# A change to a kernel

A Trainium2 kernel in raw Bass. Each change is traced through the code before it is run; then its result is given, and at the end why.

## The inputs

From the reference program:

~~~python
D_MODEL = 2048
BATCH = 1
SEQ = 512
DEPTH = 1
PLE_DIM = 256
ATT_HEADS = 16
ATT_HD = 64
ATT_W = ATT_HEADS * ATT_HD
ROT_DIM = ATT_HD // 4
ROPE_THETA = 500000.0
DILATION_CFG = ((128, 1), (512, 4), (2048, 16))
HG_HEADS = 8
HG_DK = 128
HG_DV = 128
HG_W = HG_HEADS * HG_DV
HG_F = HG_HEADS * HG_DK
HG_CHUNK = 64
MIX_W = ATT_W + HG_W
SPLITS = (ATT_W, ATT_W, ATT_W, ATT_W,
          HG_F, HG_F, HG_F, HG_W, HG_W)
IN_W = sum(SPLITS)
SPLIT_IDX = [int(i) for i in np.cumsum(SPLITS)[:-1]]
EPS = 1e-6
NEG = -1e30
DEPTH_2 = 2
HEAD_DIM = 128
RET_HEADS = 6
RET_W = RET_HEADS * HEAD_DIM
RET_CHUNK = 128
DIFF_HEADS = 4
DIFF_QK = HEAD_DIM // 2
DIFF_W = DIFF_HEADS * HEAD_DIM
Q_BLOCK = 128
LRU_W = 768
LRU_BLOCKS = 8
LRU_BW = LRU_W // LRU_BLOCKS
CONV_W = 4
LRU_C = 8.0
D_MIX = RET_W + DIFF_W + LRU_W
SPLIT_SIZES = (RET_W, RET_W, RET_W, RET_W,
               DIFF_W, DIFF_W, DIFF_W, DIFF_W,
               LRU_W, LRU_W)
D_IN = sum(SPLIT_SIZES)
def setup_inputs(seed=0):
    out = dict(first_inputs(seed))
    for name, value in second_inputs(seed + 1).items():
        if name != "x":
            out[name + "_2"] = value
    return out
def setup_inputs(seed=0):
    import zlib
    import numpy as np
    out = dict(_drawn_inputs(seed))
    spreads = {}
    factors = {'lb_fwd': 8.0,
     'lb_bwd': 8.0,
     'diff_lambda_k1_2': 2.853,
     'diff_subln_g_2': 3.597,
     'lru_ba_2': 64.0,
     'lru_bx_2': 63.673,
     'lru_conv_b_2': 3.939}
    for name, (base, spread) in spreads.items():
        noise = np.random.default_rng([zlib.crc32(name.encode()), seed]).standard_normal(out[name].shape)
        drawn = base * np.exp(spread * noise) if base else spread * noise
        out[name] = __import__('jax').numpy.asarray(drawn.astype(out[name].dtype))
    for name, factor in factors.items():
        out[name] = (out[name] * factor).astype(out[name].dtype)
    return out
~~~

## The kernel

This version passes the check below. Parts that the changes do not touch are left out, as marked.

~~~python
from contextlib import ExitStack
import numpy as np
import concourse.bass as bass
from concourse import mybir
F32 = mybir.dt.float32
F32R = mybir.dt.float32r
U8 = mybir.dt.uint8
I32 = mybir.dt.int32
ACT = mybir.ActivationFunctionType
ALU = mybir.AluOpType
AX = mybir.AxisListType
P = 128
S = 512
D = 2048
KT = D // P
EPS = 1e-6
NEG = -1e30
ROWS = 36
E_ROW = 16
X_ROW = 14
# ... lines 21 to 27 stand in the diff
HG_HEADS = 8
PAIRS = 8
LAYERS = 2
RET_HEADS, DIF_HEADS, LRU_TILES = 6, 4, 6
LRU_BW = 96
T_PP, T_HGG, T_HG, T_ATT, T_OUT, T_PG, T_L2 = 0, 2, 10, 42, 74, 90, 106
# ... lines 34 to 37 left out
G2_PRE, G2_POST, G2_SUB, CONV_W, CONV_B, BA, BX, LAM = 0, 16, 32, 33, 57, 63, 69, 75
PAR2 = 81
C_INV, C_EPS, C_LAM = 0, 3, 4
CST = 8
LRU_PAIRS = [(a, b) for b in range(LRU_TILES) for a in range(LRU_TILES)
# ... lines 43 to 49 stand in the diff
                 values={4: 0, 7: 1, 11: 2, 15: 3}, turn_late={0: 3}, values_late={0: 2, 2: 3}, last=2, out=3, v_copy=2)
class Tile:
    def __init__(self, c, *terms):
        self.c, self.terms = c, terms
    def plus(self, n):
        return Tile(self.c + n, *self.terms)
    def times(self, k, add=0):
        v = self.c * k + add
        for m, i in self.terms:
            v = i * (m * k) + v
        return v
    def pair(self):
        v = self.c // 2
        for m, i in self.terms:
            v = i * (m // 2) + v
        return v
    @property
    def odd(self):
        return self.c % 2
def build(nc, wt, xT, pT, pos1, pos2, par1, par2, dlam, gw, cst, idn, masks, bias, dec, cmask, out):
    ctx = ExitStack()
    with ctx:
        sems = {}
        def sb(name, shape, dt=F32):
            return ctx.enter_context(nc.sbuf_tensor(name, shape, dt))
        def sem(name):
            if name not in sems:
                sems[name] = ctx.enter_context(nc.semaphore(name))
            return sems[name]
# ... lines 79 to 85 left out
        MIX = sb("mixed", [P, KT, S])
        W = sb("work", [P, ROWS, S])
# ... lines 88 to 90 left out
        MSK = sb("level_masks", [P, 8, P], U8)
        ONES = sb("ones", [P, P])
        IDN = sb("identity", [P, P])
# ... lines 94 to 98 left out
        SM = sb("small", [P, 64])
        PRIME = sb("prime", [1, len(REUSE_SIGNALS) + 1])
        Z = [ctx.enter_context(nc.psum_tensor(f"z{i}", [P, S], F32)) for i in range(2)]
        SC = [ctx.enter_context(nc.psum_tensor(f"scores{i}", [P, S], F32)) for i in range(2)]
        TP = [ctx.enter_context(nc.psum_tensor(f"turned{i}", [P, S], F32)) for i in range(2)]
        OB = ctx.enter_context(nc.psum_tensor("o_bank", [P, S], F32))
        VB = ctx.enter_context(nc.psum_tensor("v_bank", [P, S], F32))
        def row(r, n=1):
            return W[:, r, :] if n == 1 else W[:, r:r + n, :]
        def view(r, off, dims):
            a = W[:]
            return bass.AP(a.tensor, r * S + off, [a.ap[0]] + dims)
        H = 0
        E = E_ROW
# ... lines 113 to 119 stand in the diff
        CTR, STR, CTD, STD, CM, DEC = 29, 30, 31, 32, 33, 34
        NRO = 8
        RA = [0, S, 2 * S - P, 3 * S - 3 * P]
        LTB, LR, LI, LA = 3, 5, 6, 7
        GW, XC = 9, 16
        SPARE = {2: SC[0], 3: SC[1]}
        PG_BANK = {2: SC[0], 3: SC[1]}
        LX_BANK = {2: SC[0], 3: SC[1], 4: TP[0], 5: TP[1]}
# ... lines 128 to 133 left out
        FIRST = {1: [Z[0], Z[1]], 2: [Z[0], VB]}
# ... lines 135 to 137 left out
        def _(sp):
            def load(t):
                sp.dma_start(RAW[:, t.odd, :], wt[t.times(1)]).then_inc(sem("w_raw1" if t.odd else "w_raw0"), 16)
# ... lines 141 to 197 left out
        def _(pe):
            def quarter(t, q, gen=None, spare=None, behind=2):
                bank = Z[t.odd] if spare is None else spare
# ... lines 201 to 204 left out
                        pe.wait_ge(sem("z_free"), t.times(1, 1 - T_HGG - behind))
                pe.wait_ge(sem("l_ready"), t.times(4, q + 1))
                for k in range(4 * q, 4 * q + 4):
                    if gen is not None:
                        pe.wait_ge(sem("u_ready"), gen * 16 + k + 1)
                    for n, (w, u) in enumerate(((WH, UH), (WH, UL), (WL, UH))):
                        mm = pe.matmul(bank[:], w[:, k, :], u[:, k, :], start=(k == 0 and n == 0),
                                       stop=(k == KT - 1 and n == 2))
                mm.then_inc(sem("w_free"), 1)
            def three_tiles(t, gen):
                pe.wait_ge(sem("z_free"), t.times(1, -T_HGG))
                for q in range(4):
                    pe.wait_ge(sem("l_ready"), t.times(4, 8 + q + 1))
                    for k in range(4 * q, 4 * q + 4):
# ... lines 219 to 222 left out
                        for x, bank in enumerate((Z[0], Z[1], SC[0])):
                            for n, (w, u) in enumerate(((hi, UH), (hi, UL), (lo, UH))):
                                mm = pe.matmul(bank[:], w[x], u[:, k, :], start=(k == 0 and n == 0),
                                               stop=(k == KT - 1 and n == 2))
                    mm.then_inc(sem("w_free"), 3)
            def pair_step(t, k, gen, block=1):
                q = k // 4
                if k == 0:
                    pe.wait_ge(sem("z_free"), t.times(1, -T_HGG if block == 1 else -T_HGG - 1))
# ... lines 232 to 237 left out
                for x in range(2):
                    for n, (w, u) in enumerate(((hi, UH), (hi, UL), (lo, UH))):
                        mm = pe.matmul(FIRST[block][x][:], w[x], u[:, k, :], start=(k == 0 and n == 0),
                                       stop=(k == KT - 1 and n == 2))
                if k % 4 == 3:
                    mm.then_inc(sem("w_free"), 2)
# ... lines 244 to 246 left out
            def third_tiles(t):
                for s in range(2):
                    for q in range(4):
                        quarter(t.plus(2 + s), q, spare=None if s else OUT_BANK)
            def sum_rows(src, bank, wait, done):
                pe.wait_ge(*wait)
                pe.matmul(bank[:], ONES[:], src, start=True, stop=True).then_inc(sem(done), 1)
            def sum_rows_last(n):
                pe.wait_ge(sem("sq_used"), PRIMED + n + 15)
                pe.matmul(OB[:], ONES[:], row(ACC), start=True, stop=False)
                pe.wait_ge(sem("sq_ready"), n + 16)
                pe.matmul(OB[:], ONES[:], row(SQ1), start=False, stop=True).then_inc(sem("sq_used"), 1)
            def turn_v(src, wait, done, bank=TP[0]):
                pe.wait_ge(*wait)
# ... lines 261 to 308 stand in the diff
                    mm.then_inc(sem("hav_done"), 1)
                if p == 14:
                    sum_rows(row(HSQ), TP[1], (sem("hsq_ready"), j + 1), "hss_done")
            def att_scores(j, a):
                for hd in range(2):
                    u = 2 * a + hd
                    pe.wait_ge(sem("sm_done"), PRIMED + j * 8 + max(u - 1, 0))
                    o = 64 * hd
                    pe.matmul(SC[hd][:], row(QT)[o:o + 64, a * P:(a + 1) * P], row(KTR)[o:o + 64, :],
                              start=True, stop=True).then_inc(sem("s_done"), 1)
            def att_values(j, a, bank=OB):
                if a == 0:
                    pe.wait_ge(sem("vn_ready"), j + 1)
                    if bank is OB:
                        pe.wait_ge(sem("att_done"), PRIMED + j)
                for hd in range(2):
                    pe.wait_ge(sem(f"pte{hd}"), PRIMED + j * 4 + a + 1)
                for c in range(4):
                    for hd in range(2):
                        mm = pe.matmul(bank[64 * hd:64 * hd + 64, a * P:(a + 1) * P],
                                       row(VN)[:, c * P + 64 * hd:c * P + 64 * hd + 64],
                                       row(PT + hd)[:, c * P:(c + 1) * P], start=(c == 0), stop=(c == 3))
                mm.then_inc(sem("av_done"), 1)
            def att_turn(j, a):
                for hd in range(2):
                    pe.wait_ge(sem("p_ready"), j * 8 + 2 * a + hd + 1)
                    pe.wait_ge(sem(f"pte{hd}"), PRIMED + j * 4 + a)
                    for c in range(4):
                        mm = pe.transpose(TP[hd][:, c * P:(c + 1) * P], row(PRB + hd)[:, c * P:(c + 1) * P], IDN[:])
                    mm.then_inc(sem("pt_done"), 1)
# ... lines 339 to 353 left out
            def ret_work(j, p, b):
# ... lines 355 to 363 left out
                if p == 6:
# ... lines 365 to 367 left out
                    for c in range(4):
                        mm = pe.matmul(OB[:, c * P:S], row(VN)[:, c * P:(c + 1) * P], view(0, RA[c], [[1, S - c * P]]),
# ... lines 370 to 373 left out
                if p == 9:
                    pe.wait_ge(sem("ra_ready"), PRIMED + j * 4 + 4)
                    for g in range(2):
                        use = [n for n, (x, y) in enumerate(LRU_PAIRS) if y == b]
                        for n in use:
                            mm = pe.matmul(SC[g][:], view(GW, (g * NG + n) * P, [[1, P]]), row(XC + LRU_PAIRS[n][0]),
# ... lines 380 to 388 left out
            def dif_values(j, a):
# ... lines 390 to 393 left out
                for c in range(a + 1):
                    mm = pe.matmul(OB[:, a * P:(a + 1) * P], row(VN)[:, c * P:(c + 1) * P],
                                   row(PT)[:, c * P:(c + 1) * P], start=(c == 0), stop=(c == a))
                mm.then_inc(sem("dav_done"), 1)
            def dif_turn(j, a):
                pe.wait_ge(sem("dp_ready"), j * 4 + a + 1)
                pe.wait_ge(sem("dpte"), PRIMED + j * 4 + a)
                for c in range(a + 1):
                    mm = pe.transpose(TP[0][:, c * P:(c + 1) * P], row(PRB)[:, c * P:(c + 1) * P], IDN[:])
# ... lines 403 to 422 left out
            def step(t, work=None, j=None, between={}, behind=(2, 2, 2, 2), **kw):
                for p in range(16):
                    s, q = divmod(p, 4)
                    if t is not None:
                        quarter(t.plus(s), q, behind=behind[s])
                    if work is not None:
                        WORK[work](j, p, **kw)
                    if p in between:
                        between[p]()
# ... lines 432 to 515 left out
        def _(act):
            def high(t, q, taken=None):
                n = t.plus(1)
                act.wait_ge(sem("w_raw1" if n.odd else "w_raw0"), n.pair() * 16 + 16)
                act.wait_ge(sem("w_free"), t.times(4, q + 1) if taken is None else taken)
# ... lines 521 to 528 left out
            def copy(dst, src, done=None, **kw):
                i = act.activation(dst, src, ACT.Copy, **kw)
                if done:
                    i.then_inc(sem(done), 1)
            def inv_root(bank, dst, width, wait, done, out=None):
                act.wait_ge(*wait)
# ... lines 535 to 572 stand in the diff
                if p == 14:
                    act.wait_ge(sem("hg_done"), PRIMED + j)
                    inv_root(TP[1], row(HRO), P, (sem("hss_done"), j + 1), "hro_ready")
            def att_turned(j, a):
                act.wait_ge(sem("pt_done"), PRIMED + j * 8 + 2 * a + 1)
                act.wait_ge(sem("av_done"), PRIMED + j * 4 + a)
                copy(row(PT), TP[0][:], "pte0")
            def att_work(j, p, late=None, at=GROUPED):
                if p in at["softmax"]:
                    a = at["softmax"][p]
                    for hd in range(2):
                        u = 2 * a + hd
                        act.wait_ge(sem("sm_done"), PRIMED + j * 8 + u + 1)
                        act.wait_ge(sem("pt_done"), PRIMED + j * 8 + max(u - 1, 0))
# ... lines 587 to 590 left out
                if p == at["v_copy"]:
                    act.wait_ge(sem("av_done"), PRIMED + j * 4)
# ... lines 593 to 596 left out
            def ret_work(j, p, load=None, b=None, cl=None):
                if p == 9:
                    if cl is not None:
                        act.wait_ge(sem("cl_ready"), cl)
                    for g in range(2):
                        act.wait_ge(sem("gate_done"), j * 2 + g + 1)
                        act.wait_ge(sem("scan_done"), PRIMED + j)
                        act.activation(row(LR + g), SC[g][:], ACT.Exp, bias=SM[:, 32 + 6 * g + b:33 + 6 * g + b],
                                       scale=-1.0).then_inc(sem("gate_read"), 1)
# ... lines 606 to 636 left out
            def dif_root(j):
                inv_root(TP[1], row(NRO), P, (sem("dss_done"), j + 1), "dro_ready")
            def dif_work(j, p, late=None):
                at = GROUPED
                if p in at["softmax"]:
                    a = at["softmax"][p]
                    w = (a + 1) * P
                    for hd in range(2):
# ... lines 645 to 647 left out
                        act.activation(row(PRB + hd)[:, 0:w], row(SMR + hd)[:, 0:w], ACT.Exp, bias=SM[:, hd:hd + 1],
                                       scale=-1.0, accum_out=SM[:, 2 + hd:3 + hd]).then_inc(sem("dexp_done"), 1)
# ... lines 650 to 653 left out
                if p == at["v_copy"]:
                    act.wait_ge(sem("dav_done"), PRIMED + j * 4)
                    act.wait_ge(sem("dv_turned"), j + 1)
                    copy(row(VN), VB[:], "dvn_ready")
                if p in at["turn"]:
                    dif_turned(j, at["turn"][p])
# ... lines 660 to 666 stand in the diff
                        for n in range(4 if q == 0 else 0):
                            high_apart(t.plus(4), n, 0, XV)
                    elif t is not None:
# ... lines 670 to 679 stand in the diff
                        gate_sigmoid(gates + s)
            def operand(t, src, scale=None, new=None, late=None, weights=True, done=None, taken=None):
                act.wait_ge(sem("w_free"), t.times(4))
                for q, (a, b) in enumerate(((0, 8), (8, 12), (12, 14), (14, 16))):
                    if late is not None and a == 14:
                        act.wait_ge(*late)
                    with act.Fori(a, b) as m:
                        if new is not None:
                            act.wait_ge(sem("h_new"), m + 1 + new)
                        if scale is None:
                            act.activation(UH[:, m, :], src[:, m, :], ACT.Copy).then_inc(sem("uh_ready"), 1)
                        else:
                            act.activation(UH[:, m, :], src[:, m, :], ACT.Copy,
                                           scale=scale[:, bass.ds(m, 1)]).then_inc(sem("uh_ready"), 1)
# ... lines 694 to 705 left out
            def out_slots(t, n, gain, root, loads=(), last="next", pair=False):
                def one(tt, m, s, used, first=False, quarters=4, taken=None, bank=None):
# ... lines 708 to 712 left out
                    bank = Z[s] if bank is None else bank
# ... lines 714 to 790 left out
            def sines(n):
                act.wait_ge(sem("angle_ready"), n * 2)
                for r in (COS, SIN):
                    act.activation(row(r), row(r), ACT.Sin).then_inc(sem("table_ready"), 1)
                act.preload_act_table_set("natural_log_exp_and_others")
                act.wait_ge(sem("table_ready"), n * 2)
                act.dma_start(tabs[n * 2 - 2:n * 2].rearrange("n p t -> p n t"), row(COS, 2)).then_inc(sem("tables_out"), 16)
# ... lines 798 to 801 left out
            gate_exps(3, 4)
            next_weights(5)
            gate_exps(5)
            next_weights(6)
            sines(1)
# ... lines 807 to 819 stand in the diff
                step(Tile(T_ATT, (4, i)), gate=i + 8, work="att", j=i - 1, late=i - 2)
            def operand_quarter(q):
                high(Tile(T_OUT), q, 4 * T_OUT + q - 3)
                if q == 2:
                    act.wait_ge(sem("att_done"), PRIMED + 4)
                if q == 3:
                    act.wait_ge(sem("att_done"), PRIMED + PAIRS - 2)
                for m in range(4 * q, min(4 * q + 4, 14)):
                    copy(UH[:, m, :], MIX[:, m, :], "uh_ready")
            def late_tile():
                act.wait_ge(sem("att_done"), PRIMED + PAIRS - 1)
# ... lines 831 to 833 left out
            step(Tile(T_OUT - 4), gate=PAIRS + 7, work="att", j=PAIRS - 2, late=PAIRS - 3, apart=True,
                 between={p: lambda q=q: operand_quarter(q) for p, q in ((13, 0), (14, 1), (15, 2))})
            step(None, work="att", j=PAIRS - 1, late=PAIRS - 2, at=LAST_PAIR, between={0: lambda: operand_quarter(3), 6: late_tile,
                 **{p: lambda q=q: next_output(q) for p, q in ((5, 0), (9, 1), (13, 2))}})
            act.wait_ge(sem("att_done"), PRIMED + PAIRS)
            copy(UH[:, 15, :], MIX[:, 15, :], "uh_ready")
            def layer_params(l):
                for n in range(2):
                    act.wait_ge(sem("lam_dot"), l + 1)
                    act.activation(SM[:, 10 + n:11 + n], SM[:, 8 + n:9 + n], ACT.Exp).then_inc(sem("lam_exp"), 1)
                act.wait_ge(sem("lam_abs"), l + 1)
                act.activation(SM[:, 18:24], SM[:, 12:18], ACT.Exp, scale=-1.0).then_inc(sem("lam_e"), 1)
# ... lines 846 to 854 left out
                act.activation(row(SQ0 + s), (Z[s] if bank is None else bank)[:], ACT.Exp, scale=-1.0).then_inc(sem("z_free"), 1)
# ... lines 856 to 969 left out
        def _(v):
            def wait_apart(name, value):
                value = value if isinstance(value, int) else v.to_reg(value)
                v.wait_ge(sem("ones_set"), 1)
                v.wait_ge(sem(name), value)
# ... lines 975 to 977 left out
                v.tensor_tensor(dst, (Z[t.odd] if bank is None else bank)[:], row(RSTD), ALU.mult).then_inc(sem("z_free"), 1)
            def sigmoid_of(r):
                v.tensor_scalar(row(r), row(r), 1.0, None, ALU.add)
                v.drain()
                v.reciprocal(row(r), row(r))
                v.drain()
            def bounded():
                v.drain()
                v.tensor_scalar(row(TM), row(RW), GATE_MIN, None, ALU.max).then_inc(sem("g_bounded"), 1)
            def gate_tile(t, n, dst, bank=None):
                rstd_mul(t, row(RW), bank)
                bounded()
                v.wait_ge(sem("gexp"), n + 1)
                v.tensor_tensor(dst, row(RW), row(TM), ALU.mult)
                v.drain()
            def rotated(t, dst, cos, sin, half, scale):
                z = Z[t.odd]
                v.drain()
                v.wait_ge(sem("w_free"), t.times(4, 4))
                v.scalar_tensor_tensor(out=row(dst), in0=z[:], scalar=scale, in1=row(cos), op0=ALU.mult, op1=ALU.mult)
                for o in range(0, P, half):
                    first = (o // half) % 2 == 0
                    x = o + half if first else o - half
                    i = v.scalar_tensor_tensor(out=row(TM)[o:o + half], in0=z[x:x + half, :], scalar=-scale if first else scale,
                                               in1=row(sin)[o:o + half], op0=ALU.mult, op1=ALU.mult)
                i.then_inc(sem("z_free"), 1)
                v.drain()
                v.tensor_tensor(row(dst), row(dst), row(TM), ALU.add)
            def take_heads(done):
                v.drain()
                v.tensor_copy(row(QT), row(QN))
                v.tensor_copy(row(KTR), row(KN)).then_inc(sem(done), 1)
# ... lines 1010 to 1051 stand in the diff
                    v.drain()
                    dst = MIX[:, j, :]
                    v.scalar_tensor_tensor(out=dst, in0=row(HTMP), scalar=PR1[:, G_HG:G_HG + 1], in1=dst,
                                           op0=ALU.mult, op1=ALU.mult).then_inc(sem("hg_done"), 1)
            def att_turned(j, a):
                v.wait_ge(sem("pt_done"), PRIMED + j * 8 + 2 * a + 2)
                v.wait_ge(sem("av_done"), PRIMED + j * 4 + a)
                v.tensor_copy(row(PT + 1), TP[1][:]).then_inc(sem("pte1"), 1)
            def att_out(j, bank=OB):
                v.wait_ge(sem("av_done"), PRIMED + j * 4 + 4)
                v.tensor_tensor(MIX[:, j + 8, :], bank[:], MIX[:, j + 8, :], ALU.mult).then_inc(sem("att_done"), 1)
            def att_work(j, p, late=None, at=GROUPED):
                if p in at["scores"]:
                    a = at["scores"][p]
                    for hd in range(2):
                        u = 2 * a + hd
                        wait_apart("s_done", j * 8 + u + 1)
                        v.tensor_tensor_reduce(row(SMR + hd), SC[hd][:], row(BIAS + a), -1.0, 3.0e38, ALU.add, ALU.min,
                                               SM[:, hd:hd + 1]).then_inc(sem("sm_done"), 1)
# ... lines 1071 to 1135 left out
            def dif_work(j, p, m=None, late=None):
                at = GROUPED
                if p in at["scores"]:
                    a = at["scores"][p]
                    w = (a + 1) * P
                    for hd in range(2):
                        wait_apart("ds_done", j * 8 + 2 * a + hd + 1)
                        v.tensor_tensor_reduce(row(SMR + hd)[:, 0:w], SC[hd][:, 0:w], row(CM)[:, S - w:S], -1.0, 3.0e38,
                                               ALU.add, ALU.min, SM[:, hd:hd + 1]).then_inc(sem("dsm_done"), 1)
                if p in at["softmax"]:
# ... lines 1146 to 1153 left out
                    v.scalar_tensor_tensor(out=row(PRB)[:, 0:w], in0=row(PRB + 1)[:, 0:w], scalar=SM[:, 6:7],
                                           in1=row(PRB)[:, 0:w], op0=ALU.mult, op1=ALU.add).then_inc(sem("dp_ready"), 1)
                if late is not None and p == at["out"]:
                    dif_out(late, m - 1)
            WORK = {"hg": hg_work, "att": att_work, "ret": ret_work, "dif": dif_work}
            def step(t, rot=None, scales=None, gate=None, hg=None, work=None, j=None, lru=None, take=None, fin=None, open_gate=False, between={}, **kw):
                for p in range(16):
                    s, q = divmod(p, 4)
                    if rot is not None:
                        if p in (3, 7):
                            rotated(t.plus(s), QN if p == 3 else KN, *rot, scales[s])
                        if p == 11:
                            rstd_mul(t.plus(2), row(VTA))
# ... lines 1167 to 1172 stand in the diff
                        lru_gate(t.plus(s), lru + s, s)
                    if work is not None:
                        v.drain()
                        WORK[work](j, p, **kw)
                    if p in between:
# ... lines 1178 to 1184 stand in the diff
                            d = 0 if p == 4 else 2
                            v.tensor_scalar(row(FF if p == 4 else FB), row(SE), LB[:, d + 1, :][:, hg_col(hg)],
                                            LB[:, d, :][:, hg_col(hg)], ALU.mult, ALU.add)
                    if hg is not None and p == 14:
                        hg_prepare(j if work == "hg" else None)
                    if take is not None and p == 13:
                        take_heads(take)
                    if fin is not None and p == 1:
                        v.wait_ge(sem("gexp"), fin + 1)
                        v.tensor_tensor(MIX[:, fin, :], row(RW), row(TM), ALU.mult)
                        v.drain()
                    if gate is not None and p == 15:
                        if open_gate:
                            rstd_mul(t.plus(3), row(RW))
                            bounded()
                        else:
                            gate_tile(t.plus(3), gate[0], MIX[:, gate[1], :])
            def hg_col(i):
                return bass.ds(i, 1)
            def lru_gate(t, n, b):
                gate_tile(t, n, row(RW))
                v.tensor_tensor(MIX[:, 10 + b, :], MIX[:, 10 + b, :], row(RW), ALU.mult).then_inc(sem("lru_done"), 1)
# ... lines 1207 to 1307 left out
            def angles(n):
# ... lines 1309 to 1314 left out
                ang, nn, rr, mm = (row(ANG + r) for r in range(4))
# ... lines 1316 to 1324 left out
                v.scalar_tensor_tensor(out=rr, in0=nn, scalar=-c2, in1=rr, op0=ALU.mult, op1=ALU.add)
                v.drain()
                v.scalar_tensor_tensor(out=rr, in0=nn, scalar=-c3, in1=rr, op0=ALU.mult, op1=ALU.add)
                v.drain()
                v.tensor_scalar(mm, rr, TWO_PI / 4, -TWO_PI, ALU.is_gt, ALU.mult)
                v.drain()
                v.scalar_tensor_tensor(out=mm, in0=rr, scalar=TWO_PI / 4, in1=mm, op0=ALU.add, op1=ALU.add)
                v.drain()
                v.wait_ge(sem("tables_out"), n * 16)
                v.tensor_scalar(dst_c, mm, PI, -PI, ALU.min, ALU.max).then_inc(sem("angle_ready"), 1)
                v.tensor_scalar(dst_s, rr, PI, -PI, ALU.min, ALU.max).then_inc(sem("angle_ready"), 1)
                v.drain()
            v.memset(ONES[:], 1.0).then_inc(sem("ones_set"), 1)
            for k in range(2):
                v.wait_ge(sem("ph_ready"), k + 1)
                v.tensor_tensor(PL[:, k, :], MIX[:, 14 + k, :], PH[:, k, :].bitcast(F32),
                                ALU.subtract).then_inc(sem("p_split"), 1)
            v.wait_ge(sem("cs_loaded"), 32)
            v.tensor_tensor(SM[:, 0:8], PR1[:, LBF + 8:LBF + 16], PR1[:, LBF:LBF + 8], ALU.subtract)
            v.tensor_tensor(SM[:, 8:16], PR1[:, LBB + 8:LBB + 16], PR1[:, LBB:LBB + 8], ALU.subtract).then_inc(sem("lb_diff"), 1)
            v.drain()
            low(0, W[:, H:H + 16, :], PR1[:, G_PRE:G_PRE + 16], 0, 12)
            v.wait_ge(sem("e_out"), 16)
            low(0, W[:, H:H + 16, :], PR1[:, G_PRE:G_PRE + 16], 12, 16)
            v.wait_ge(sem("masks_loaded"), 16)
            v.tensor_copy(MSK[:].rearrange("p n t -> p (n t)"), MIX[:, 6:8, :].rearrange("p a b -> p (a b)"))
# ... lines 1351 to 1389 left out
            step(None, work="att", j=PAIRS - 1, late=PAIRS - 2, at=LAST_PAIR, fin=15,
                 between={0: lambda: low_quarter(0), 1: lambda: low_quarter(1), 2: lambda: low_quarter(2),
# ... lines 1392 to 1398 left out
                v.wait_ge(sem("z_free"), cnt)
# ... lines 1400 to 1424 left out
            for l in range(LAYERS):
# ... lines 1426 to 1443 left out
                step(Tile(T_L2 + R_RET, (PER_LAYER, l)), rot=(CTR, STR, 64), scales=scr, take="rqt_ready", gate=(gl, 0),
                     between={p: lambda m=m: lru_conv(m, l) for p, m in ((0, 2), (4, 3), (7, 4), (9, 5))})
# ... lines 1446 to 1448 left out
                step(Tile(T_L2 + R_DIF, (PER_LAYER, l)), rot=(CTD, STD, 32), scales=scd, take="dqt_ready",
                     gate=(gl + 6, 6), work="ret", j=l * RET_HEADS + RET_HEADS - 1, m=5)
# ... lines 1451 to 1465 left out
                v.wait_ge(sem("gexp"), gl + 16)
# ... lines 1467 to 1478 left out
            for m in range(POOL_LAST, KT, 2):
# ... lines 1480 to 1482 left out
                for o in range(2):
                    v.tensor_tensor(W[:, m + o, :], W[:, m + o, :], LAST[m + o - POOL_LAST][:],
                                    ALU.add).then_inc(sem("h_last"), 1)
# ... lines 1486 to 1490 left out
def constants():
# ... lines 1492 to 1497 left out
            cst[p, 0] = inv1[p % 32]
        cst[p, 1] = invr[p % 64]
        cst[p, 2] = invd[p % 32]
    cst[:, C_EPS] = EPS
    for l in range(LAYERS):
# ... lines 1503 to 1511 stand in the diff
    count = np.zeros((S, S))
    for w, dil in ((128, 1), (512, 4), (2048, 16)):
        half = (w // 2) // dil
        count += (d % dil == 0) & (np.abs(d) // dil <= half)
    bias = np.where(count > 0, np.log(np.maximum(count, 1)), NEG).astype(np.float32)
    bias = np.ascontiguousarray(bias.reshape(4, P, S).transpose(1, 0, 2))
# ... lines 1518 to 1524 left out
def layout(i):
# ... lines 1526 to 1528 left out
    aq, ak, av, ag, hq, ff, fb, hv, hg = (range(8 * n, 8 * n + 8) for n in range(9))
# ... lines 1530 to 1573 left out
~~~

## The check

Each version is built for the chip and then run in the instruction-level simulator with its race detector on. The run must end, and the outputs must be finite and agree with the reference within bounds. A version can fail by a data race, a semaphore race, a deadlock, NaN or inf, wrong values, a read of memory that it has not written, or a refusal by the build. The simulator fills memory that was never written with NaN and refuses most reads of bytes that still belong to an earlier tile. The race detector takes semaphore waits and drains, with what follows from them, as order. Queue order serves between TensorE's matmuls and transposes, except in the row-tile case below; on another engine it does not order a compute instruction's write after an earlier compute instruction's read, whatever the distance. It also counts as data races, when nothing orders them, two engines on one PSUM bank and 32-partition quadrant, reads included; two matmuls from different row tiles of one tiling mode into one bank and quadrant; and two Pool instructions in which different Q7 cores both read or both write the same 16 partitions, the cores being counted from each operand's start partition. A wait on an engine's compute instruction covers its earlier compute instructions. Most reads of SBUF or PSUM bytes last written under another tensor's name are refused, padding included.

## Change 1, to the kernel above

~~~diff
--- before.py
+++ after.py
@@ -21,7 +21,7 @@
 PRIMED = 1
 POOL_LAST = 10
 GATE_MIN = -42.0
-REUSE_SIGNALS = ("hav_done", "hg_done", "lv_free", "hro_ready", "att_done", "pte0", "pte1", "sm_done", "pt_done", "av_done",
+REUSE_SIGNALS = ("hav_done", "hg_done", "x8_free", "cmp_free", "dia_free", "hro_ready", "att_done", "pte0", "pte1", "sm_done", "pt_done", "av_done",
                  "ra_ready", "ret_done", "dpte", "dsm_done", "dif_done", "dpt_done", "dav_done", "rav_done", "scan_done",
                  "gate_read", "sq_used")
 ATT_W, ATT_HD = 1024, 64
@@ -43,7 +43,7 @@
              if any(max(LRU_BW * n, P * a) < min(LRU_BW * (n + 1), P * (a + 1)) and
                     max(LRU_BW * n, P * b) < min(LRU_BW * (n + 1), P * (b + 1)) for n in range(8))]
 NG = len(LRU_PAIRS)
-LEVEL_AT = {1: 0, 2: 1, 3: 2, 4: 3, 6: 4, 7: 5, 8: 6, 10: 7, 11: 8, 12: 9}
+ROUNDS = 5
 GROUPED = dict(scores={0: 0, 4: 1, 8: 2, 12: 3}, softmax={1: 0, 5: 1, 9: 2, 13: 3}, turn={4: 0, 8: 1, 12: 2},
                values={8: 0, 12: 1}, turn_late={0: 3}, values_late={0: 2, 4: 3}, last=4, sums=5, out=5, v_copy=4)
 LAST_PAIR = dict(scores={0: 0, 2: 1, 6: 2, 10: 3}, softmax={1: 0, 4: 1, 8: 2, 12: 3}, turn={3: 0, 6: 1, 10: 2, 14: 3},
@@ -113,7 +113,10 @@
         SQ0, SQ1, ACC, RSTD = 32, 33, 34, 35
         ANG, COS, SIN = 8, 12, 13
         FB, FF, Q, VT, QB, KF, QF, KB, TT, HVN, AT = 0, 1, 2, 3, 4, 5, 6, 7, 8, 10, 11
-        HSQ, HRO, HTMP, KM, KS, SG, SE = 15, 16, 17, 18, 19, 20, 21
+        HSQ, HRO, HTMP, KS, SG, SE = 15, 16, 17, 19, 20, 21
+        AC = HTMP
+        KM = {1: 22, 2: 18, 3: 26, 4: 22, 5: 18}
+        QM = {1: 23, 2: 24, 3: 27, 4: 23, 5: 24}
         QT, KTR, VTA, QN, KN, RW, TM = 22, 23, 24, 25, 26, 27, 28
         CT1, ST1, BIAS = 29, 30, 31
         SMR, PRB, VN, PT = 0, 2, 4, 5
@@ -261,48 +264,65 @@
                 for c in range(4):
                     mm = pe.transpose(bank[:, c * P:(c + 1) * P], src[:, c * P:(c + 1) * P], IDN[:])
                 mm.then_inc(sem(done), 1)
+            def small_level(j, n, bank, slot):
+                if n == 0:
+                    pe.wait_ge(sem("qk_ready"), j * 5 + 1)
+                else:
+                    pe.wait_ge(sem("cf_ready"), j * ROUNDS + n)
+                    pe.wait_ge(sem("cb_ready"), j * ROUNDS + n)
+                for x in range(0, S, 32):
+                    o, at = x % P, slot * P + x // P * 32
+                    kk = row(KM[n] if n else KS)[:, x:x + 32]
+                    qq = row(QM[n] if n else Q)[:, x:x + 32]
+                    mm = pe.matmul(bank[o:o + 32, at:at + 32], kk, qq, start=True, stop=True)
+                return mm
+            def half_level(j, n):
+                pe.wait_ge(sem("qk_ready"), j * 5 + n - 4)
+                h = 1 << (n - 1)
+                for x in range(0, S, 2 * h):
+                    o = x % P
+                    pe.matmul(VB[o:o + h, x + h:x + 2 * h], row(KF)[:, x:x + h], row(QF)[:, x + h:x + 2 * h],
+                              start=True, stop=True)
+                    mm = pe.matmul(VB[o + h:o + 2 * h, x:x + h], row(KB)[:, x + h:x + 2 * h], row(QB)[:, x:x + h],
+                                   start=True, stop=True)
+                return mm
             def hg_work(j, p):
-                def level(n):
-                    pe.wait_ge(sem("qk_ready"), j * 9 + max(n, 1))
-                    if 1 <= n <= 7:
-                        pe.wait_ge(sem("km_ready"), j * 7 + n)
-                    if n < 2:
-                        pe.wait_ge(sem("lv_free"), PRIMED + j * 10)
-                    elif n < 9:
-                        pe.wait_ge(sem("lv_free"), PRIMED + j * 10 + n - 1)
-                    if n <= 8:
-                        bank = SC[n % 2]
-                        g = max(32, 1 << n) if n < 8 else P
-                        for x in range(0, S, g):
-                            o, keys = x % P, slice(x, x + g)
-                            queries = keys
-                            if n == 0:
-                                kk, qq = row(KS)[:, keys], row(Q)[:, queries]
-                            elif n < 8:
-                                h = 1 << (n - 1)
-                                kk = row(KM)[:, keys]
-                                qq = view(QB, x, [[2 * h, g // (2 * h)], [2 * S + h, 2], [1, h]])
-                            else:
-                                c = x // P
-                                kk = row(KB if c % 2 else KF)[:, keys]
-                                c ^= 1
-                                qq = row(QF if c % 2 else QB)[:, c * P:(c + 1) * P]
-                            mm = pe.matmul(bank[o:o + g, keys], kk, qq, start=True, stop=True)
-                    else:
-                        pe.wait_ge(sem("hvn_ready"), j + 1)
-                        pe.wait_ge(sem("hro_ready"), PRIMED + j)
-                        for c in range(4):
-                            bank = TP[c // 2]
-                            kk = row(KF if c < 2 else KB)[:, c * P:(c + 1) * P]
-                            qq = row(QF)[:, 256:512] if c < 2 else row(QB)[:, 0:256]
-                            mm = pe.matmul(bank[:, (c % 2) * 256:(c % 2) * 256 + 256], kk, qq, start=True, stop=True)
-                    mm.then_inc(sem("lv_done"), 1)
                 if p == 1:
                     turn_v(row(VT), (sem("z_free"), j * 4 + (T_HG + 4 - T_HGG)), "hv_turned")
-                if p in LEVEL_AT:
-                    level(LEVEL_AT[p])
+                    pe.wait_ge(sem("x8_free"), PRIMED + j)
+                    for n in range(3):
+                        mm = small_level(j, n, SC[0], n)
+                    mm.then_inc(sem("lv_done"), 1)
+                if p == 5:
+                    pe.wait_ge(sem("cmp_free"), PRIMED + j * 2)
+                    for n in range(3, 6):
+                        small_level(j, n, SC[1], n - 3)
+                    pe.wait_ge(sem("dia_free"), PRIMED + j)
+                    half_level(j, 6).then_inc(sem("lv_done"), 1)
+                if p == 7:
+                    half_level(j, 7).then_inc(sem("lv_done"), 1)
+                if p == 9:
+                    pe.wait_ge(sem("qk_ready"), j * 5 + 4)
+                    pe.wait_ge(sem("cmp_free"), PRIMED + j * 2 + 1)
+                    for c in range(4):
+                        kk = row(KB if c % 2 else KF)[:, c * P:(c + 1) * P]
+                        d = c ^ 1
+                        qq = row(QF if d % 2 else QB)[:, d * P:(d + 1) * P]
+                        mm = pe.matmul(SC[0][:, c * P:(c + 1) * P], kk, qq, start=True, stop=True)
+                    mm.then_inc(sem("lv_done"), 1)
+                if p == 11:
+                    pe.wait_ge(sem("qk_ready"), j * 5 + 5)
+                    pe.wait_ge(sem("hvn_ready"), j + 1)
+                    pe.wait_ge(sem("hro_ready"), PRIMED + j)
+                    for c in range(4):
+                        bank = TP[c // 2]
+                        kk = row(KF if c < 2 else KB)[:, c * P:(c + 1) * P]
+                        qq = row(QF)[:, 256:512] if c < 2 else row(QB)[:, 0:256]
+                        mm = pe.matmul(bank[:, (c % 2) * 256:(c % 2) * 256 + 256], kk, qq, start=True, stop=True)
+                    mm.then_inc(sem("lv_done"), 1)
                 if p == 13:
-                    pe.wait_ge(sem("lv_free"), PRIMED + j * 10 + 10)
+                    pe.wait_ge(sem("at_ready"), j + 1)
+                    pe.wait_ge(sem("x9_free"), j + 1)
                     pe.wait_ge(sem("hg_done"), PRIMED + j)
                     for c in range(4):
                         mm = pe.matmul(OB[:], row(HVN)[:, c * P:(c + 1) * P], row(AT + c), start=(c == 0), stop=(c == 3))
@@ -535,38 +555,45 @@
                 act.activation(dst, bank[:], ACT.Ln, bias=CS[:, C_EPS:C_EPS + 1], scale=1.0 / width)
                 act.drain()
                 act.activation(dst if out is None else out, dst, ACT.Exp, scale=-0.5).then_inc(sem(done), 1)
-            def gate_exp(t, src=RW, dst=TM, done="gexp"):
-                act.wait_ge(sem("z_free"), t.times(1, -T_HGG + 1))
-                act.activation(row(dst), row(src), ACT.Exp, scale=-1.0).then_inc(sem(done), 1)
+            def sigmoid(r, done):
+                act.activation(row(r), row(r), ACT.Exp, scale=-1.0)
+                act.drain()
+                act.activation(row(r), row(r), ACT.Ln, bias=ONES[:, 0:1])
+                act.drain()
+                act.activation(row(r), row(r), ACT.Exp, scale=-1.0).then_inc(sem(done), 1)
             def gate_sigmoid(n):
                 act.wait_ge(sem("g_bounded"), n + 1)
-                act.activation(row(TM), row(TM), ACT.Exp, scale=-1.0)
-                act.drain()
-                act.activation(row(TM), row(TM), ACT.Ln, bias=ONES[:, 0:1])
-                act.drain()
-                act.activation(row(TM), row(TM), ACT.Exp, scale=-1.0).then_inc(sem("gexp"), 1)
+                sigmoid(TM, "gexp")
+            def hg_copies(j, n):
+                h = 1 << (n - 1)
+                nb = S // (2 * h)
+                over = (KM[n] - QM[n]) * S
+                act.wait_ge(sem("hf_ready"), j * ROUNDS + n)
+                if n >= 4:
+                    act.wait_ge(sem("lv_done"), j * 5 + 1)
+                copy(view(QM[n], h, [[over - h, 2], [2 * h, nb], [1, h]]),
+                     view(QF, h, [[-(S + h), 2], [2 * h, nb], [1, h]]), "cf_ready")
+                act.wait_ge(sem("hb_ready"), j * ROUNDS + n)
+                copy(view(QM[n], 0, [[over + h, 2], [2 * h, nb], [1, h]]),
+                     view(QB, 0, [[3 * S + h, 2], [2 * h, nb], [1, h]]), "cb_ready")
             def hg_work(j, p):
+                if p <= 3:
+                    hg_copies(j, p + 2)
                 if p == 1:
                     act.wait_ge(sem("hav_done"), PRIMED + j)
                     act.wait_ge(sem("hv_turned"), j + 1)
                     copy(row(HVN), TP[0][:], "hvn_ready")
-                    act.wait_ge(sem("lv_done"), j * 10 + 1)
-                    copy(view(AT, 0, [[S + P, 4], [1, P]]), SC[0][:].rearrange("p (c t) -> p c t", c=4), "lv_free")
-                n = LEVEL_AT.get(p, -1) + 1
-                if 1 <= n <= 7:
-                    h = 1 << (n - 1)
-                    act.wait_ge(sem("qk_ready"), j * 9 + n)
-                    copy(view(KM, 0, [[2 * h, S // (2 * h)], [h, 2], [1, h]]),
-                         view(KF, 0, [[2 * h, S // (2 * h)], [2 * S + h, 2], [1, h]]), "km_ready")
-                if n == 9:
-                    act.wait_ge(sem("lv_done"), j * 10 + 9)
-                    act.wait_ge(sem("lv_free"), PRIMED + j * 10 + 8)
+                if p == 7:
+                    act.wait_ge(sem("lv_done"), j * 5 + 3)
+                    copy(view(AT, 0, [[S + P, 4], [1, P]]), VB[:].rearrange("p (c t) -> p c t", c=4), "dia_free")
+                if p == 9:
+                    act.wait_ge(sem("lv_done"), j * 5 + 4)
                     copy(view(AT, P, [[2 * S + 2 * P, 2], [S - P, 2], [1, P]]),
-                         SC[0][:].rearrange("p (a b t) -> p a b t", a=2, b=2), "lv_free")
-                if n == 10:
-                    act.wait_ge(sem("lv_done"), j * 10 + 10)
+                         SC[0][:].rearrange("p (a b t) -> p a b t", a=2, b=2), "x8_free")
+                if p == 11:
+                    act.wait_ge(sem("lv_done"), j * 5 + 5)
                     copy(view(AT, 256, [[S, 2], [1, 256]]), TP[0][:].rearrange("p (a t) -> p a t", a=2))
-                    copy(view(AT + 2, 0, [[S, 2], [1, 256]]), TP[1][:].rearrange("p (a t) -> p a t", a=2), "lv_free")
+                    copy(view(AT + 2, 0, [[S, 2], [1, 256]]), TP[1][:].rearrange("p (a t) -> p a t", a=2), "x9_free")
                 if p == 13:
                     act.wait_ge(sem("hav_done"), PRIMED + j + 1)
                     act.activation(row(HSQ), OB[:], ACT.Square).then_inc(sem("hsq_ready"), 1)
@@ -660,7 +687,7 @@
                 if late is not None and p == at["sums"]:
                     dif_root(late)
             WORK = {"hg": hg_work, "att": att_work, "ret": ret_work, "dif": dif_work}
-            def step(t, gate=None, gates=None, hg=False, work=None, j=None, apart=False, between={}, **kw):
+            def step(t, gate=None, gates=None, hg=None, work=None, j=None, apart=False, between={}, **kw):
                 for p in range(16):
                     s, q = divmod(p, 4)
                     if t is not None and apart and s == 3:
@@ -670,10 +697,13 @@
                         high(t.plus(s), q)
                     if p in between:
                         between[p]()
-                    if hg and p in (3, 7, 11):
-                        gate_exp(t.plus(s), SG, SE, "sg_exp")
                     if work is not None:
                         WORK[work](j, p, **kw)
+                    if hg is not None and p in (3, 7, 11):
+                        act.wait_ge(sem("sg_bounded"), hg * 3 + p // 4 + 1)
+                        sigmoid(SE, "sg_exp")
+                    if hg is not None and p == 15:
+                        hg_copies(hg, 1)
                     if gate is not None and p == 15:
                         gate_sigmoid(gate)
                     if gates is not None and q == 3:
@@ -807,13 +837,13 @@
             gate_exps(6)
             next_weights(7)
             gate_exps(7)
-            step(Tile(T_HG), hg=True, between={7: lambda: sines(2), 11: lambda: sines(3)})
+            step(Tile(T_HG), hg=0, between={7: lambda: sines(2), 11: lambda: sines(3)})
             act.wait_ge(sem("tables_out"), 64)
             act.dma_start(row(CT1), tabs[0]).then_inc(sem("tab1_loaded"), 16)
             act.dma_start(row(ST1), tabs[1]).then_inc(sem("tab1_loaded"), 16)
             act.dma_start(W[:, BIAS:BIAS + 4, :], bias).then_inc(sem("tab1_loaded"), 16)
             with act.Fori(1, HG_HEADS) as i:
-                step(Tile(T_HG, (4, i)), hg=True, work="hg", j=i - 1)
+                step(Tile(T_HG, (4, i)), hg=i, work="hg", j=i - 1)
             step(Tile(T_ATT), gate=8, work="hg", j=HG_HEADS - 1)
             step(Tile(T_ATT + 4), gate=9, work="att", j=0)
             with act.Fori(2, PAIRS - 1) as i:
@@ -1010,42 +1040,72 @@
             def hg_prepare(j):
                 v.drain()
                 if j is not None:
-                    v.wait_ge(sem("lv_done"), j * 10 + 10)
+                    v.wait_ge(sem("lv_done"), j * 5 + 5)
                 v.tensor_scalar(row(KF), row(FF), -1.0, 1.0, ALU.mult, ALU.add)
                 v.tensor_scalar(row(KB), row(FB), -1.0, 1.0, ALU.mult, ALU.add)
                 v.tensor_tensor(view(QB, 0, [[2 * S, 2], [1, S]]), view(FB, 0, [[S, 2], [1, S]]),
-                                view(Q, 0, [[0, 2], [1, S]]), ALU.mult)
+                                view(Q, 0, [[0, 2], [1, S]]), ALU.mult).then_inc(sem("hf_ready"), 1)
+                v.drain()
+                v.tensor_tensor(row(KS), row(KF), row(KB), ALU.add).then_inc(sem("hb_ready"), 1)
                 v.tensor_tensor(view(TT, 0, [[S, 2], [1, 256]]), view(FB, 0, [[S, 2], [2, 256]]),
-                                view(FB, 1, [[S, 2], [2, 256]]), ALU.mult)
-                v.drain()
-                v.tensor_tensor(row(KS), row(KF), row(KB), ALU.add).then_inc(sem("qk_ready"), 1)
+                                view(FB, 1, [[S, 2], [2, 256]]), ALU.mult).then_inc(sem("qk_ready"), 1)
+            def products(j, n):
+                h = 1 << (n - 1)
+                nb = S // (2 * h)
+                starts = [0, 256, 384, 448, 480, 496, 504, 508]
+                tr, to = (FB, 0) if n == 1 else (TT, starts[n - 2])
+                if n <= ROUNDS:
+                    v.wait_ge(sem("cf_ready"), j * ROUNDS + n)
+                else:
+                    v.wait_ge(sem("lv_done"), j * 5 + n - 4)
+                x = view(QF, h, [[-(S + h), 2], [2 * h, nb], [1, h]])
+                y = view(tr + 1, to, [[1, 2], [2, nb], [0, h]])
+                i = v.tensor_tensor(x, x, y, ALU.mult)
+                if n < ROUNDS:
+                    i.then_inc(sem("hf_ready"), 1)
+                if n <= ROUNDS:
+                    v.wait_ge(sem("cb_ready"), j * ROUNDS + n)
+                x = view(QB, 0, [[3 * S + h, 2], [2 * h, nb], [1, h]])
+                y = view(tr, to + 1, [[-1, 2], [2, nb], [0, h]])
+                v.tensor_tensor(x, x, y, ALU.mult).then_inc(sem("hb_ready" if n < ROUNDS else "qk_ready"), 1)
+                if 2 <= n <= 7:
+                    to2 = starts[n - 1]
+                    v.tensor_tensor(view(TT, to2, [[S, 2], [1, nb]]), view(TT, to, [[S, 2], [2, nb]]),
+                                    view(TT, to + 1, [[S, 2], [2, nb]]), ALU.mult)
+                v.drain()
+            def merge(bank, levels):
+                for slot, n in enumerate(levels):
+                    src = bank[:, slot * P:(slot + 1) * P]
+                    if n == 0:
+                        i = v.tensor_copy(row(AC)[:, 0:P], src)
+                    else:
+                        i = v.copy_predicated(row(AC)[:, 0:P], MSK[:, n, :], src)
+                    if slot == 2:
+                        i.then_inc(sem("cmp_free"), 1)
+                    v.drain()
             def hg_work(j, p):
-                n = LEVEL_AT.get(p, 0)
-                if 1 <= n <= 8:
-                    h = 1 << (n - 1)
-                    nb = S // (2 * h)
-                    v.wait_ge(sem("lv_done"), j * 10 + n + 1)
-                    tr, to = (FB, 0) if n == 1 else (TT, [0, 256, 384, 448, 480, 496, 504, 508][n - 2])
-                    x = view(QF, h, [[-(S + h), 2], [2 * h, nb], [1, h]])
-                    y = view(tr + 1, to, [[1, 2], [2, nb], [0, h]])
-                    v.tensor_tensor(x, x, y, ALU.mult)
-                    x = view(QB, 0, [[3 * S + h, 2], [2 * h, nb], [1, h]])
-                    y = view(tr, to + 1, [[-1, 2], [2, nb], [0, h]])
-                    v.tensor_tensor(x, x, y, ALU.mult).then_inc(sem("qk_ready"), 1)
-                    if 2 <= n <= 7:
-                        to2 = [0, 256, 384, 448, 480, 496, 504, 508][n - 1]
-                        v.tensor_tensor(view(TT, to2, [[S, 2], [1, nb]]), view(TT, to, [[S, 2], [2, nb]]),
-                                        view(TT, to + 1, [[S, 2], [2, nb]]), ALU.mult)
-                    if n <= 7:
-                        if n == 1:
-                            wait_apart("lv_free", PRIMED + j * 10 + 1)
-                        m = MSK[:, n, :]
-                        mk = bass.AP(m.tensor, m.offset, [m.ap[0], [0, 4], [1, P]])
-                        v.copy_predicated(view(AT, 0, [[S + P, 4], [1, P]]), mk,
-                                          SC[n % 2][:].rearrange("p (c t) -> p c t", c=4)).then_inc(sem("lv_free"), 1)
-                        v.drain()
-                    else:
-                        v.drain()
+                if p <= 1:
+                    products(j, p + 1)
+                if p == 2:
+                    v.wait_ge(sem("lv_done"), j * 5 + 1)
+                    merge(SC[0], (0, 1, 2))
+                    products(j, 3)
+                    products(j, 4)
+                if p == 3:
+                    products(j, 5)
+                if p == 5:
+                    products(j, 6)
+                    merge(SC[1], (3, 4, 5))
+                if p == 7:
+                    products(j, 7)
+                if p == 9:
+                    products(j, 8)
+                    v.wait_ge(sem("dia_free"), PRIMED + j + 1)
+                    for g in range(4):
+                        a = W[32 * g:32 * g + 32]
+                        dst = bass.AP(a.tensor, a.offset + AT * S + 32 * g, [a.ap[0], [S + P, 4], [1, 32]])
+                        i = v.tensor_copy(dst, row(AC)[32 * g:32 * g + 32, 0:P].rearrange("p (c t) -> p c t", c=4))
+                    i.then_inc(sem("at_ready"), 1)
                 if p == 15:
                     v.wait_ge(sem("hro_ready"), PRIMED + j + 1)
                     v.tensor_tensor(row(HTMP), OB[:], row(HRO), ALU.mult)
@@ -1167,6 +1227,8 @@
                     if hg is not None:
                         if p in (3, 7, 11):
                             rstd_mul(t.plus(s), row(SG))
+                            v.drain()
+                            v.tensor_scalar(row(SE), row(SG), GATE_MIN, None, ALU.max).then_inc(sem("sg_bounded"), 1)
                         if p == 15:
                             rstd_mul(t.plus(3), row(VT))
                     if lru is not None and q == 3:
@@ -1178,7 +1240,6 @@
                         between[p]()
                     if hg is not None and p in (4, 8, 12):
                         v.wait_ge(sem("sg_exp"), hg * 3 + p // 4)
-                        sigmoid_of(SE)
                         if p == 12:
                             v.tensor_tensor(row(Q), row(SG), row(SE), ALU.mult)
                         else:
@@ -1503,9 +1564,9 @@
         li = 0.8 - 0.6 * np.exp(-0.3 * l)
         cst[:, C_LAM + 2 * l], cst[:, C_LAM + 2 * l + 1] = li, 1.0 - li
     a = np.arange(P)
-    x = a[:, None] ^ a[None, :]
+    x = (a[:, None] % 32) ^ (a[None, :] % 32)
     masks = np.zeros((P, 8, P), np.float32)
-    for n in range(1, 8):
+    for n in range(1, 6):
         masks[:, n, :] = (x >= 1 << (n - 1)) & (x < 1 << n)
     t = np.arange(S)
     d = t[:, None] - t[None, :]
~~~

### Trace

1. The hunks in order.
- `REUSE_SIGNALS`: `lv_free` out; `x8_free`, `cmp_free`, `dia_free` primed. `at_ready`, `x9_free`, `hf_ready`, `hb_ready`, `cf_ready`, `cb_ready`, `sg_bounded` start at 0.
- `LEVEL_AT` becomes `ROUNDS = 5`.
- Rows: `AC` = 17 (`HTMP`); `KM` in 22, 18, 26; `QM` in 23, 24, 27. These alias `QT`, `KTR`, `VTA`, `KN`, `RW`.
- PE: `small_level` packs levels 0-2 into `SC[0]` and 3-5 into `SC[1]`; `half_level` writes levels 6 and 7 into `VB`; level 8 at p=9, level 9 at p=11.
- ACT: `sigmoid`, `hg_copies`, `AT` copies at p=7, 9, 11; `hg` is now an index.
- DVE: `hg_prepare`, `products`, `merge`, scatter of `AC` into `AT`; `SE` bounded; `sigmoid_of(SE)` removed.
- Masks taken modulo 32, levels 1-5.

2. Counts per head. `hf_ready`: 1 from `hg_prepare` plus products 1-4 gives 5; `hb_ready` the same. `cf_ready`/`cb_ready`: `hg_copies` n=1..5 gives 5. `qk_ready`: prepare plus products 5-8 gives 5. `lv_done`: p=1, 5, 7, 9, 11 gives 5. `cmp_free` 2; `x8_free`, `x9_free`, `dia_free` and `at_ready` 1. Head 0: `half_level(0,6)` waits for `qk_ready` 2 (products 5), level 7 for 3, p=9 for 4, p=11 for 5. Head 7: `hg_prepare` of head 7 waits for `lv_done` 35, the end of head 6. The counts agree.

3. Is there a cycle? ACT p=0 copies level 2 after products 1, which needs `cf_ready` 1, given at p=15 of the earlier step. PE p=1 needs `cf_ready` 2 only. ACT p=1 waits for `hv_turned` (issued before `small_level`) and for products 2. DVE p=2 runs products 3 and 4, the latter needing ACT p=2, which needs `hf_ready` 4 from products 3 and `lv_done` 1. None of these waits for a weight quarter later than PE has been given. No cycle among the printed lines.

4. Values. `kk = KM[n]`, `qq = QM[n]`: the first copy puts QF upper halves in QM upper and KF lower halves in KM lower; the second puts QB lower and KB upper (`3*S + h` from row 4 is row 7). Every byte of both rows is written. `half_level` 7 fills the two 64-blocks off the diagonal, level 6 the 32-blocks, and the scatter the four diagonal 32-blocks. Each matmul has `start=True, stop=True`, which clears bits and not data, so packing is sound. All contractions are 128 deep, so these are column tiles, not row tiles. The ACT copy of all of `VB` at p=7 also reads the diagonal 32-blocks that no new matmul writes; whether earlier code wrote `VB` is in lines left out.

5. In-place products against the copies. Products n rewrites QF/KF after `cf_ready` j*5+n and QB/KB after `cb_ready`, so the ACT reads are finished. Products 6, 7, 8 wait for `lv_done` j*5+2, +3, +4, the PE reads of the same rows. In `hg_prepare` KS reads KF and KB after the new drain, and products 1 follows the `v.drain()` ahead of `WORK`.

6. Reuse of KM/QM rows. Level 4 rewrites rows 22/23 after `lv_done` j*5+1, which covers level 1 and 2 reads. `hg_copies(hg, 1)` for the next head waits for `hf_ready`, which follows `lv_done` j*5+5.

7. Aliases in the step `T_ATT` with `work="hg"`, j=7. `rotated(KN)` at p=7 writes row 26, `rstd_mul` at p=11 row 24, `take_heads` at p=13 rows 22/23, `gate_tile` row 27. DVE has waited for `lv_done` j*5+2 in products 6 at p=5, so the PE reads of levels 3-5 are done. `rotated(QN)` at p=3 writes rows 25 and 28, not in `KM`/`QM`. Head 0's first write of rows 22/23 depends on users left out.

8. `SC[0]`. PE p=1 waits for `x8_free` PRIMED+j, the ACT read of level 8 of head j-1. `merge(SC[0])` waits for `lv_done` 1. PE p=9 waits for `cmp_free` PRIMED+2j+1, that merge. Closed.

9. `SC[1]`. `merge(SC[1])` follows the wait for `lv_done` j*5+2 in products 6, raised on the last level-6 matmul; MATMULs complete in program order according to the Trainium skill, "TensorE: Matmul & The Clock Gate". PE p=5 of head j waits for `cmp_free` 1+2j: for j=1 the value 3, both merges of head 0. After head 7 the attention scores wait for `sm_done` and follow p=13, which waits for `at_ready`, issued after both merges.

10. `VB`. PE p=5 waits for `dia_free` PRIMED+j, the ACT read of head j-1. ACT reads after `lv_done` j*5+3. PE next touches `VB` in attention after p=13, whose `x9_free` wait covers the earlier ACT read.

11. `AT` writers. ACT p=7 writes the diagonals; the reads of head j-1 ended at `hav_done`, waited at ACT p=1. The DVE scatter waits for `dia_free` PRIMED+j+1. PE p=13 waits for `at_ready` and `x9_free`, and the latter covers the ACT copy of p=9. The scatter's operands both start at partition 32g.

12. `AC` aliases `HTMP`. The scatter reads row 17 at p=9 and p=15 writes it; the `v.drain()` before each `WORK` call lies between. The merge of the next head at p=2 also follows such a drain. Inside `merge` a drain parts every write of `AC`.

13. `SE` and `SG`. DVE writes SE at p=3 after a drain that follows its own p=12 read; ACT waits for `sg_bounded` hg*3+1, runs the sigmoid in place with drains, and DVE p=4 waits for `sg_exp` hg*3+1. At p=7 `rstd_mul` rewrites SG; the read by the max at p=3 is parted from it by the drains of `WORK` for heads 1-7.

14. Does head 0 have those drains? There `work` is None. At p=3 DVE reads SG; at p=4 it waits for `sg_exp` 1, which follows from `sg_bounded` 1, raised by that read, so the SG write at p=7 is ordered. The p=4 read of SE precedes the drain at p=7, ahead of the SE write. At p=11 the same chain holds.

15. Accuracy of the bound. exp(42) is about 1.7e18, finite, and the function is the logistic with the input cut at -42, where the gate is below 1e-18. `Q = SG * SE` uses the unbounded SG. Exp and Ln share the preloaded set; after `sines` at p=7 in `between`, the preload precedes the sigmoid.

16. TP banks. Level 9 writes `TP[0]` after `hvn_ready` and `TP[1]` after `hro_ready`. `turn_v` of the next head follows p=13's `x9_free` wait. `TT`: products n writes the next section and drains.

17. Weighing. No printed line gives a race, a deadlock or a wrong count. Two points rest on lines left out: the never-refreshed diagonal of `VB` read at p=7 for head 0, and earlier users of rows 22-27. The riskiest new access is the DVE scatter over the ACT diagonal copy, closed by `v.wait_ge(sem("dia_free"), PRIMED + j + 1)`. The forecast is a pass, with an unwritten read of `VB` as the main reservation.

Verdict before the run: it passes the check (chance of passing: 60 in 100).

### Result

The version read memory that it had not written, or went out of bounds.

~~~text
RuntimeError: Attempt to read data for psum tensor v_bank (id: 8) accessed memory that's partially uninitialized
~~~

## Trying a fix

Steps 4 and 17 found it: `v_bank` is `VB`, "partially uninitialized" its diagonal 32-blocks, the likely refused read the p=7 `AT` copy of head 0. A repair can write them once beforehand; `hg_prepare` for head 0 sits before the PE's `qk_ready` wait, leaving the copy untouched.

~~~diff
--- before.py
+++ after.py
@@ -1042,4 +1042,6 @@
                 if j is not None:
                     v.wait_ge(sem("lv_done"), j * 5 + 5)
+                else:
+                    v.memset(VB[:], 0.0)
                 v.tensor_scalar(row(KF), row(FF), -1.0, 1.0, ALU.mult, ALU.add)
                 v.tensor_scalar(row(KB), row(FB), -1.0, 1.0, ALU.mult, ALU.add)
~~~

The memset writes all of `VB` before `qk_ready` is raised; `half_level` waits for that and the ACT copy for `lv_done`, so both follow it. The zero blocks are replaced in `AT` by the scatter, and no count changes. `SC[0]` and `SC[1]` are read only where written. The risks are an earlier `VB` user in left-out lines and a later fault that the refused read hid; a pass is the likelier outcome. Chance of passing: 77 in 100.

The patched version passed the check.

The pass confirms that the unwritten blocks of `VB` were what the check refused. The patch only quiets the check: the zeros reach `AT` and the scatter replaces them, so results are those of the change, though the patched version was not run on a chip. It gives up no part of the change and adds one VectorE write. That `hg_prepare` runs its `else` branch for head 0 rests on VectorE's call of `step` for that head, which is left out.

## Why change 1 failed

For most reads the simulator asks whether each byte that an instruction reads was last written under the name of the tensor read, not whether the value matters later. `half_level(j, 6)` writes 16 blocks of 32×32 and `half_level(j, 7)` 8 blocks of 64×64: 49152 of 65536 elements. `start=True` clears bits, not data (the Trainium skill, "PSUM — Partial Sum Buffer"), so it writes nothing outside a matmul's output. The primed `dia_free` lets head 0 through without any earlier user of the bank.

The kernel before the change also copied a whole bank after writing only diagonal blocks, but from `SC[0]`. That bank was filled earlier by `quarter` through `SPARE`, whose call is left out. The change moved the read to `VB`.

By the code, only the checker objects. The DVE scatter overwrites exactly those blocks of `AT` after `dia_free` PRIMED+j+1, and PE reads `AT` only after `at_ready`. Not run on a chip.

The trace in hindsight. Step 4 found the read and left it at "whether earlier code wrote `VB` is in lines left out". Step 17 kept it as "the main reservation" and forecast a pass, which assumed an unseen earlier writer. It also called the DVE scatter "the riskiest new access", while the refused read was the ACT copy of `VB`.

The printed code pointed the other way. The removed lines of `hg_work` never used `VB`, and T_HG = 10 is early. In the printed lines outside the change, apart from its allocation, `VB` is named only in `FIRST[2]` and in `dif_work`'s `copy(row(VN), VB[:], "dvn_ready")`. `three_tiles`, `SPARE` and `PG_BANK` name other banks. The left-out lines prevented proof beforehand; the refused read then showed that no earlier code had filled the bank.

Step 10 tested only reuse, and its remark that PE next touches `VB` in attention rests on unprinted lines. The counts of steps 2, 3 and 9 recount correctly. The second reservation, rows 22-27, is unchanged in the patched version and raised no fault there.

To carry over. When an instruction reads more of a PSUM bank, or of any other memory, than the writes before it fill, count the written elements and name the writer of the rest on the first trip. A primed reuse semaphore names no writer, and the simulator refuses the read even if the copied values are overwritten later.
